# A change to a kernel

A Trainium2 kernel in raw Bass. Each change is traced through the code before it is run; then its result is given, and at the end why.

## The inputs

From the reference program:

~~~python
D_MODEL = 1024
BATCH = 1
SEQ = 512
DEPTH = 2
N_A_LAYERS = DEPTH // 2
N_B_LAYERS = DEPTH - N_A_LAYERS
EPS = 1e-6
CHUNK = 128
A_WIDTH = 2 * D_MODEL
A_GROUP_WIDTH = 256
A_GROUPS = A_WIDTH // A_GROUP_WIDTH
HEAD_DIM = 128
DILATED_GROUPS = ((128, 1), (512, 4), (2048, 16))
N_GROUPS = len(DILATED_GROUPS)
Q_HEADS_PER_GROUP = D_MODEL // HEAD_DIM
KV_HEADS_PER_GROUP = 2
Q_PER_KV = Q_HEADS_PER_GROUP // KV_HEADS_PER_GROUP
N_Q_HEADS = N_GROUPS * Q_HEADS_PER_GROUP
N_KV_HEADS = N_GROUPS * KV_HEADS_PER_GROUP
B_WIDTH = Q_HEADS_PER_GROUP * HEAD_DIM
BAND = 128
DEPTH_2 = 1
HEAD_DIM_2 = 64
FOX_HEADS = 8
DIFF_HEADS = 4
FOX_WIDTH = FOX_HEADS * HEAD_DIM_2
DIFF_WIDTH = DIFF_HEADS * 2 * HEAD_DIM_2
MIX_WIDTH = FOX_WIDTH + DIFF_WIDTH
IN_WIDTH = 3 * FOX_WIDTH + FOX_HEADS + 3 * DIFF_WIDTH
D_FF = ((8 * D_MODEL // 3 + 255) // 256) * 256
BLOCK_Q = 128
_drawn_inputs = setup_inputs
def setup_inputs(seed=0):
    out = dict(first_inputs(seed))
    for name, value in second_inputs(seed + 1).items():
        if name != "x":
            out[name + "_2"] = value
    return out
def setup_inputs(seed=0):
    import zlib
    import numpy as np
    out = dict(_drawn_inputs(seed))
    spreads = {}
    factors = {'a_ada_b': 8.0,
     'a_norm_g': 4.894,
     'a_sgu_g': 8.0,
     'a_b_spatial': 8.0,
     'kv_ada_b': 8.0,
     'kv_norm_g': 8.0,
     'k_norm_g': 8.0,
     'b_ada_b': 8.0,
     'b_norm_g': 8.0,
     'b_q_norm_g': 8.0,
     'ln1_g_2': 42.424,
     'ln2_g_2': 42.761,
     'b_f_2': 192.487,
     'fox_qk_g_2': 59.235,
     'diff_qk_g_2': 64.0,
     'diff_lam_2': 3.196,
     'diff_norm_g_2': 200.0}
    for name, (base, spread) in spreads.items():
        noise = np.random.default_rng([zlib.crc32(name.encode()), seed]).standard_normal(out[name].shape)
        drawn = base * np.exp(spread * noise) if base else spread * noise
        out[name] = __import__('jax').numpy.asarray(drawn.astype(out[name].dtype))
    for name, factor in factors.items():
        out[name] = (out[name] * factor).astype(out[name].dtype)
    return out
~~~

## The kernel

This version passes the check below. Parts that the changes do not touch are left out, as marked.

~~~python
import math
import numpy as np
import concourse.bass as bass
from concourse import mybir
from concourse.alu_op_type import AluOpType as ALU
F32 = mybir.dt.float32
F32R = mybir.dt.float32r
ACT = mybir.ActivationFunctionType
AX = mybir.AxisListType.X
P = 128
TOK = 512
TB = TOK // P
# ... lines 13 to 38 left out
ROWS = [("whole", w) for w in range(W_GU1 + FF_GROUPS[0][2])]
for group, (first, count, whole) in enumerate(FF_GROUPS):
# ... lines 41 to 113 left out
def program(nc, d):
    base = 16512
    top = [base]
    def at(name, shape, off, dt=F32):
        return nc.alloc_sbuf_tensor_at(name, shape, dt, offset=off)
# ... lines 119 to 226 left out
    qk = [[at(f"qk{s}_{n}", [P, TOK], big + (4 * s + n) * 2 * KB) for n in range(4)] for s in range(2)]
# ... lines 228 to 230 left out
    c_rows = [at(f"c_rows{kind}", [P, 4, TOK], big + (24 + 16 * kind) * KB) for kind in range(2)]
    c_row = [c_rows[n % 2][:, n // 2, :] for n in range(8)]
    c_masked = [at(f"c_masked{n}", [P, TOK], big + (32 + 16 * (n % 2) + 2 * (n // 2)) * KB) for n in range(8)]
    cum_dram = nc.dram_tensor("cum_rows", (8, TOK), F32, kind="Internal").ap()
    sq_hi_2, sq_lo_2 = at("sq_hi_2", [P, TOK], T[2], F32R), at("sq_lo_2", [P, TOK], up + 70 * KB, F32R)
    s_2 = [at(f"s_2{s}", [P, 2, TOK], off) for s, off in enumerate((up + 56 * KB, up + 60 * KB, off_blocks))]
# ... lines 237 to 270 left out
    G = [nc.alloc_psum_tensor(f"acc{n}", [P, TOK], F32) for n in range(4)]
# ... lines 272 to 317 left out
    qk2_done, s2_freed, max2_part, exp2_done = sem("qk2_done"), sem("s2_freed"), sem("max2_part"), sem("exp2_done")
    inv2_done, p2_ready, turn2_done, pt2_done, pv2_done = sem("inv2_done"), sem("p2_ready"), sem("turn2_done"), sem("pt2_done"), sem("pv2_done")
# ... lines 320 to 334 left out
    UNITS2 = [(kind, qb) for qb in range(TB) for kind in (2, 0, 1)]
# ... lines 336 to 364 left out
    TURNS = [[(0, P), (1, 0), (1, P), (2, 0)], [(2, P), (3, 0), (3, P)]]
    TURNS += [[(c, lo) for c in pair for lo in (2 * P, 3 * P)] for pair in ((0, 1), (2, 3))]
    def s_reads(u):
        before = sum(2 if kind == 2 else 1 for kind, qb in UNITS2[:u])
        return before, before % 2
    block = nc.Block()
    with block:
        @block.sync
        def _(sp):
# ... lines 374 to 418 left out
            def first_load(half):
                for par in range(2):
                    part = slice(1024 * half, 1024 * half + 1024)
# ... lines 422 to 476 left out
            def tail_load(n):
                used = FF_GROUPS[2][1] * 256 if n >= ROW_OF["whole", W_DOWN[2]] else 2048
                src = weights[bass.ds(n, 1), :, 0:used].rearrange("a p n -> p (a n)")
                kind, before = ROWS[n - 2]
                if kind == "whole":
# ... lines 482 to 492 left out
        def _(pool):
# ... lines 494 to 510 left out
            for e in range(2):
                if e:
                    pool.wait_ge(half_ready, 1)
                part = slice(64 * e, 64 * e + 64)
# ... lines 515 to 537 left out
        def _(act):
# ... lines 539 to 591 left out
            def v_chunk(u, par, first=False):
                n = 2 * u + par - W_V
                for hb in range(2):
                    act.wait_ge(mm_done, 4 * u + 2 * par + hb + 1)
                    if first:
# ... lines 597 to 682 left out
            def head(n, p, mho, attend, project):
# ... lines 684 to 694 left out
                def exps(c):
                    act.wait_ge(max_done, 4 * m + c + 1)
                    lo = P if c == 0 else 0
                    nc.scalar.activation(s_b[c][:, lo:256], s_b[c][:, lo:256], ACT.Exp, bias=row_stat[:, 0, 0, c:c + 1],
# ... lines 699 to 704 left out
                def turn_copy(m, c):
                    act.wait_ge(turn_done, 4 * m + c + 1)
                    ge(act, pv_done, 4 * m + c - 1)
                    width = P * len(TURNS[c])
                    nc.scalar.activation(p_t[c % 2][:, 0:width], (T0, T1)[c % 2][:, 0:width], ACT.Copy).then_inc(pt_act, 1)
# ... lines 710 to 747 left out
            head(0, 0, None, False, True)
            head(1, 1, None, True, True)
            head(2, 0, 0, True, True)
            with act.Fori(2, QH // 2) as i:
                head(2 * i - 1, 1, i - 2, True, True)
                head(2 * i, 0, i - 1, True, True)
            head(QH - 1, 1, QH // 2 - 2, True, True)
            head(QH, 0, QH // 2 - 1, True, False)
# ... lines 756 to 794 left out
            def turn2_copy(n):
                act.wait_ge(turn2_done, n + 1)
                width = (UNITS2[n % 12][1] + 1) * P
                nc.scalar.activation(pt_2[n % 3][:, 0:width], T0[:, 0:width], ACT.Copy).then_inc(pt2_done, 1)
# ... lines 799 to 809 left out
            def spread_load():
                act.wait_ge(cum_stored, 16)
                for kind in range(2):
                    rows = cum_dram.rearrange("(a k) t -> k a t", k=2)[kind]
                    act.dma_start(c_rows[kind][:, :, :], rows.partition_broadcast(P)).then_inc(c_row_loaded, 16)
# ... lines 815 to 823 left out
            for t in range(1, 5):
# ... lines 825 to 827 left out
                for u in range(12):
# ... lines 829 to 835 left out
                    kind, qb = UNITS2[u]
                    width = (qb + 1) * P
                    sets = 2 if kind == 2 else 1
                    act.wait_ge(s2_freed, 16 * a + s_reads(u)[0] + sets)
                    for e in range(sets):
                        ex = nc.scalar.activation(s_2[n % 3][:, e, 0:width], s_2[n % 3][:, e, 0:width], ACT.Exp, scale=-1.0,
# ... lines 842 to 959 left out
            for group, (first, count, whole) in enumerate(FF_GROUPS):
# ... lines 961 to 992 left out
        def _(dve):
# ... lines 994 to 997 left out
            def to_lo(u, par, used=2048):
                dve.wait_ge(hi_done, 2 * u + par - 1)
                ge(dve, lo_done, 2 * u + par - 2)
                hi, lo = weights_at(u, par)
                nc.vector.tensor_tensor(lo[:, 0:used], w_raw[par][:, 0:used], f32(hi[:, 0:used]), ALU.subtract).then_inc(lo_done, 1)
            def to_lo_half(u, par, half):
                dve.wait_ge(hi_done, 2 * u + par - 1)
                dve.wait_ge(lo_done, 2 * u + par - 2)
                part = slice(1024 * half, 1024 * half + 1024)
# ... lines 1007 to 1022 left out
            def add_bias(lo, hi):
                dve.wait_ge(ada_done, hi - FIRST_MODS)
                nc.vector.tensor_tensor(mods[:, lo:hi], mods[:, lo:hi], mod_bias[:, lo:hi], ALU.add).then_inc(mods_ready, 1)
# ... lines 1026 to 1036 left out
            def square_rest(n, hi, full, lo):
                dve.wait_ge(qsq_ready, n)
                nc.vector.tensor_tensor(lo[:, :], full[:, :], f32(hi[:, :]), ALU.subtract).then_inc(qlo_ready, 1)
# ... lines 1040 to 1054 left out
            def x_norm(k, e, first):
# ... lines 1056 to 1061 left out
                dve.wait_ge(hx_start, first + 1)
# ... lines 1063 to 1065 left out
            def h_rest(e, kt, shift, dilate, h=(h_hi, h_lo)):
                dve.wait_ge(hhi_done, 8 * e + kt + 1)
                src, hi, lo = hx[kt % 2][:, :], f32(h[0][:, kt, :]), h[1][:, kt, :]
                if dilate:
                    src, hi, lo = dilated(src), four(hi), four(lo)
                stt(lo, src, mods[:, shift + kt:shift + kt + 1], hi, ALU.add, ALU.subtract).then_inc(hlo_done, 1)
# ... lines 1072 to 1080 left out
            def x_rest(i, m, dilate=False):
                dve.wait_ge(xghi_done, 8 * i + m + 1)
                if dilate:
                    src, hi, lo = dilated(x[:, m, :]), four(f32(h_hi[:, m, :])), four(h_lo[:, m, :])
                else:
                    src, hi, lo = x[:, m, :], f32(xg_hi[:, m, :]), xg_lo[m][:, :]
                stt(lo, src, gscale[:, m:m + 1], hi, ALU.mult, ALU.subtract).then_inc(xglo_done, 1)
# ... lines 1088 to 1097 left out
            def rescale(n, acc, mm, dilate=False):
                dve.wait_ge(mm_done, mm)
# ... lines 1100 to 1103 left out
            def update_x(m, acc, gate, mm, n, dilate=False):
                dve.wait_ge(mm_done, mm)
                xm = dilated(x[:, m, :]) if dilate else x[:, m, :]
                stt(xm, four(acc) if dilate else acc, mods[:, bass.ds(m + gate, 1)], xm, ALU.mult, ALU.add).then_inc(acc_freed, n)
            def up_unit(kt):
# ... lines 1109 to 1113 left out
                pair = slice(2 * kt, 2 * kt + 2)
# ... lines 1115 to 1272 left out
            def head(n, p, mh, mho, attend, project):
# ... lines 1274 to 1276 left out
                first = attend and isinstance(n, int) and n == 1
                later = 0 if first else 1
# ... lines 1279 to 1283 left out
                def z_divide(part, parts):
                    dve.wait_ge(z_part, 2 * n - 1 + later)
                    s = slice(TOK // parts * part, TOK // parts * (part + 1))
# ... lines 1287 to 1291 left out
                def logits(c):
# ... lines 1293 to 1298 left out
                    lo = P if c == 0 else 0
                    stt(s_b[c][:, lo:256], bias_blocks[:, lo:256], slope(0), bank[:, lo:256], ALU.mult, ALU.add)
                    for g in (1, 2):
                        s = slice(P * (g + 1), P * (g + 2))
# ... lines 1303 to 1336 left out
                def weigh(side, c):
                    lo, hi = (P if c == 0 else 0, 256) if side == 0 else (256, TOK)
                    return nc.vector.tensor_scalar(s_b[c][:, lo:hi], s_b[c][:, lo:hi], row_weight[:, 4 * side + c:4 * side + c + 1], None, ALU.mult)
# ... lines 1340 to 1353 left out
                if attend:
# ... lines 1355 to 1359 left out
                    if project:
                        z_divide(0, 2 if first else 1)
                if project:
                    q_rest(0)
                if first:
# ... lines 1365 to 1367 left out
                if project:
                    if not first:
# ... lines 1370 to 1377 left out
                if attend:
# ... lines 1379 to 1382 left out
                    if first:
                        z_divide(1, 2)
                    if project:
                        z_gate(2 if first else 1)
# ... lines 1387 to 1410 left out
                    z_gate(2)
                    dve.wait_ge(acc_freed, 2 * W_OUTB - 16)
            head(0, 0, None, None, False, True)
            head(1, 1, 0, None, True, True)
            head(2, 0, 0, 0, True, True)
            with dve.Fori(2, QH // 2) as i:
                head(2 * i - 1, 1, i - 1, i - 2, True, True)
                head(2 * i, 0, i - 1, i - 1, True, True)
            head(QH - 1, 1, QH // 2 - 1, QH // 2 - 2, True, True)
            head(QH, 0, QH // 2 - 1, QH // 2 - 1, True, False)
            head_output(QH + 1, 1)
            head_rest(QH + 1, 1, QH // 2 - 1)
            gain(3, SCALE_1, G_LN1, 2)
            shift_split(1, SHIFT_1)
            nc.vector.memset(gate_one[:, :], 1.0).then_inc(fgate_dve, 1)
            for c in range(4):
                w = W_OUTB + c
                if c == 3:
                    dve.wait_ge(wfhi_done, 1)
                    nc.vector.tensor_tensor(wf_lo[:, :, 0:8], wf_raw[:, :, :], f32(wf_hi[:, :, 0:8]), ALU.subtract).then_inc(wflo_done, 1)
                for half in range(2):
                    update_x(2 * c + half, G[2 * (w % 2) + half][:, :], GATE_B, 2 * w + half + 1, 1, True)
                    if 0 < 2 * c + half < KT - 1:
                        x_rest(1, 2 * c + half - 1)
                if c < 3:
                    to_lo(*divmod(w + 2, 2))
            x_rest(1, KT - 2)
            u, par = divmod(W_Q2 + 1, 2)
            hi, lo = weights_at(u, par)
            dve.wait_ge(gate_hi_half, 1)
            ge(dve, lo_done, 2 * u + par - 2)
            nc.vector.tensor_tensor(lo[:, 0:1024], w_raw[par][:, 0:1024], f32(hi[:, 0:1024]), ALU.subtract)
            dve.wait_ge(hi_done, 2 * u + par - 1)
            nc.vector.tensor_tensor(lo[:, 1024:2048], w_raw[par][:, 1024:2048], f32(hi[:, 1024:2048]), ALU.subtract).then_inc(lo_done, 1)
            x_rest(1, KT - 1)
            x_norm(N_X2, 3, 1)
            h_split(3, SHIFT_1, False)
            shift_sum(1, 1)
            rescale(2, G[0][:, :], 2 * W_Q2 + 1)
            square_rest(31, sq_hi_2, sq[0], sq_lo_2)
            dve.wait_ge(fgate_act, 1)
            nc.vector.tensor_scalar(gate_min[:, :], T0[0:8, :], bf_col[:, :], 0.0, ALU.add, ALU.min).then_inc(fgate_dve, 1)
            dve.wait_ge(bias_ready, 2)
            dve.wait_ge(acc_freed, 2 * W_Q2 - 15)
            shifted(qk[0][0][:, :], pre[2][:, :], w_shift[:, 0:1], gains[:, 1:2], 3)
            to_lo(*divmod(W_Q2 + 2, 2))
            scale_first(norm2(0, 0), qk[0][0][:, :], qk[0][0][:, :], 1.0)
            newton(norm2(0, 0), 64)
            square_rest(32, sq_hi_2, sq[0], sq_lo_2)
            scale_last(norm2(0, 0), qk[0][0][:, :])
            dve.wait_ge(fgate_act, 3)
            dve.wait_ge(fgate_dve, 2)
            nc.vector.tensor_tensor(gate_log[:, :], gate_ln[:, :], gate_min[:, :], ALU.subtract).then_inc(fgate_dve, 1)
            dve.wait_ge(fgate_dve, 3)
            nc.vector.tensor_tensor_scan(cum[:, :], gate_one[:, :], gate_log[:, :], 0.0, ALU.mult, ALU.add).then_inc(fgate_dve, 1)
            def fox_rest(a):
                dve.wait_ge(mhi_done, 2 * a + 1)
                nc.vector.tensor_tensor(m_lo[:, a, :], AD[:, :], f32(m_hi[:, a, :]), ALU.subtract).then_inc(mlo_done, 1)
            def diff_first(a):
                scale_first(norm_d(a), d_out[:, :], T1[:, :], gains[:, 5:6]).then_inc(diff_freed, 1)
            def diff_last(a):
                newton(norm_d(a), P)
                scale_last(norm_d(a), d_out[:, :])
            def rest2(k):
                square_rest(k - N_2 + 31, sq_hi_2, sq[0], sq_lo_2)
            def diff_rest(a):
                dve.wait_ge(mhi_done, 2 * a + 2)
                nc.vector.tensor_tensor(m_lo[:, 4 + a, :], d_out[:, :], f32(m_hi[:, 4 + a, :]), ALU.subtract).then_inc(mlo_done, 1)
            def least(out, score, bias, start, value):
                return nc.vector.tensor_tensor_reduce(out, score, bias, -1.0, start, ALU.add, ALU.min, value)
            def mask_rows(a):
                mask = consts[:, K_MASK:K_MASK + P].unsqueeze(1).broadcast_to([P, TB, P])
                for kind in range(2):
                    nc.vector.tensor_tensor(c_masked[2 * a + kind][:, :].rearrange("p (b k) -> p b k", b=TB),
                                            c_row[2 * a + kind].rearrange("p (b k) -> p b k", b=TB), mask, ALU.add)\
                        .then_inc(c_masked_done, 1)
            def logits2(n):
                a, u = divmod(n, 12)
                kind, qb = UNITS2[u]
                width = (qb + 1) * P
# ... lines 1491 to 1497 stand in the diff
                    for e in range(2):
# ... lines 1499 to 1505 stand in the diff
                        start = stat2[:, 0, n % 2, 1:2]
                        least(s[:, below], score[:, below], c_row[head][:, below], FAR, start).then_inc(max2_part, 1)
                    dve.wait_ge(c_masked_done, head + 1)
                    if qb > 0:
                        dve.wait_ge(max2_part, 6 * a + sum(1 for k, b in UNITS2[:u + 1] if k < 2 and b > 0))
                    least(s[:, own], score[:, own], c_masked[head][:, own], start, stat2[:, 0, n % 2, 0:1]).then_inc(s2_freed, 1)
            def weights2(n):
                a, u = divmod(n, 12)
                kind, qb = UNITS2[u]
                width = (qb + 1) * P
                sets = 2 if kind == 2 else 1
                dve.wait_ge(exp2_done, n + 1)
                i0 = 20 * a + u + sum(2 for e in UNITS2[:u] if e[0] == 2)
                nc.vector.reciprocal(stat2[:, 2, n % 2, 0:sets], stat2[:, 1, n % 2, 0:sets]).then_inc(inv2_done, 1)
                dve.wait_ge(inv2_done, i0 + 1)
                p1 = s_2[n % 3][:, 0, 0:width]
                if kind < 2:
                    nc.vector.tensor_scalar(p1, p1, stat2[:, 2, n % 2, 0:1], None, ALU.mult).then_inc(p2_ready, 1)
                else:
                    nc.vector.tensor_scalar(p1, p1, stat2[:, 2, n % 2, 0:1], None, ALU.mult).then_inc(inv2_done, 1)
                    nc.vector.tensor_tensor(lam_inv[:, 0:1], stat2[:, 2, n % 2, 1:2], neg_lam[:, :], ALU.mult).then_inc(inv2_done, 1)
                    dve.wait_ge(inv2_done, i0 + 3)
                    stt(p1, s_2[n % 3][:, 1, 0:width], lam_inv[:, 0:1], p1, ALU.mult, ALU.add).then_inc(p2_ready, 1)
            def head_normed(mi, bank):
                scale_first(norm2(0, mi), qk[0][mi][:, :], bank[:, :], gains[:, 1 + mi:2 + mi]).then_inc(acc_freed, 1)
                if mi == 2:
                    rest2(norm2(0, 3))
                newton(norm2(0, mi), 64)
                scale_last(norm2(0, mi), qk[0][mi][:, :])
            def v2_copy(t, half):
                dve.wait_ge(mm_done, 2 * (W_Q2 + 3 * t) + half + 5)
                nc.vector.tensor_copy(v_2[t % 2][:, 2 * half:2 * half + 2, :], G[half][:, :].rearrange("p (t n) -> p t n", t=2))\
                    .then_inc(acc_freed, 1)
            head_normed(1, G[1])
            rest2(norm2(0, 2))
            to_lo(*divmod(W_Q2 + 3, 2))
            head_normed(2, G[2])
            head_normed(3, G[3])
            for half in range(2):
                v2_copy(0, half)
            dve.wait_ge(c_row_loaded, 32)
            mask_rows(0)
            for t in range(1, 5):
                w0 = W_Q2 + 3 * t
                a = t - 1
                project = t < 4
                for u in range(13):
                    n = 12 * a + u
                    if not project and u == 1:
                        rest2(norm_d(a - 1))
                    if u < 12:
                        logits2(n)
                        if project and u in (4, 6, 8):
                            rest2(norm2(t, u // 2 - 1))
                        if n >= 1:
                            weights2(n - 1)
                    if project and a >= 1 and u == 0:
                        rest2(norm_d(a - 1))
                    if project and u == 2:
                        rest2(norm2(t, 0))
                    if project and u == 10:
                        dve.wait_ge(s2_freed, 16 * a + s_reads(10)[0])
                        nc.vector.tensor_scalar(consts[:, K_DIST:K_DIST + TOK], consts[:, K_DIST:K_DIST + TOK], SLOPES_D[t] / SLOPES_D[a], None,
                                                ALU.mult).then_inc(dist_scaled, 1)
                        mask_rows(t)
                    if project and u in (2, 12):
                        to_lo(*divmod(w0 + (1 if u == 2 else 3), 2))
                    if a >= 1 and u == (1 if project else 2):
                        diff_first(a - 1)
                    if a >= 1 and u == (1 if project else 5):
                        diff_last(a - 1)
                    if a >= 1 and project and u == 4:
                        fox_rest(a - 1)
                    if a >= 1 and u == (4 if project else 8):
                        diff_rest(a - 1)
                    if project and u in (3, 5, 7, 9):
                        mi = u // 2 - 1
                        kn, tile = norm2(t, mi), qk[t % 2][mi][:, :]
                        scale_first(kn, tile, G[mi % 2][:, :], gains[:, 1 + mi:2 + mi]).then_inc(acc_freed, 1)
                        newton(kn, 64)
# ... lines 1586 to 1710 left out
            for group, (first, count, whole) in enumerate(FF_GROUPS):
# ... lines 1712 to 1759 left out
        def _(pe):
            def mm(out, lhsT, rhs, start, stop):
                return nc.tensor.matmul(out, lhsT, rhs, start=start, stop=stop)
            def split(out, parts, n, pieces):
                for kt in pieces:
                    a_hi, a_lo, b_hi, b_lo = parts(kt)
                    mm(out, a_hi, b_hi, kt == 0, False)
                    mm(out, a_hi, b_lo, False, False)
                    last = mm(out, a_lo, b_hi, False, kt == n - 1)
                return last
            def columns(out, par, half, kts, hi, lo_kt, pieces=None):
# ... lines 1771 to 1773 left out
                for kt in pieces or range(kts):
                    a_hi, a_lo = wh[:, kt, P * half:P * half + P], wl[:, kt, P * half:P * half + P]
                    mm(out, a_hi, hi[:, kt, :], kt == 0, False)
                    mm(out, a_hi, lo_kt(kt), False, False)
                    last = mm(out, a_lo, hi[:, kt, :], False, kt == kts - 1)
# ... lines 1779 to 1781 left out
            def rows(out, par, t, lo, n, pieces=range(KT), h=(h_hi, h_lo), w=(wv_hi, wv_lo)):
                wh = w[0][par][:, :].rearrange("p (k n) -> p k n", k=KT)
                wl = w[1][par][:, :].rearrange("p (k n) -> p k n", k=KT)
                s = slice(P * t, P * t + P)
                return split(out, lambda kt: (h[0][:, kt, s], h[1][:, kt, s], wh[:, kt, lo:lo + n], wl[:, kt, lo:lo + n]), KT, pieces)
# ... lines 1787 to 1790 left out
            def add_squares(k, norm, sq=sq):
                pe.wait_ge(sq_added, 6 * k + 6)
                pe.wait_ge(newton_done, norm)
                mm(NB[:, :], ones, sq_sum[:, :], True, False)
                pe.wait_ge(sq_ready, 8 * k + 8)
                mm(NB[:, :], ones, sq[1][:, :], False, True).then_inc(sum_done, 1)
            def xg_lo_of(m):
                return xg_lo[m][:, :]
            def shift_bias(i, par, halves, kts):
# ... lines 1800 to 1802 left out
                for kt in kts:
                    for half in range(halves):
                        s, out = slice(P * half, P * half + P), AD[:, 2 * half:2 * half + 2]
                        mm(out, wh[:, kt, s], sh_pair[:, kt, :], (kt, half) == (0, 0), False)
                        last = mm(out, wl[:, kt, s], sh_pair[:, kt, :], False, (kt, half) == (KT - 1, halves - 1))
# ... lines 1808 to 1823 left out
            def stay_busy(n):
                for _ in range(n):
                    mm(AD[:, :], idle[:, 0:P], idle[:, :], True, True)
            pe.wait_ge(one_ready, 1)
            pe.wait_ge(c_loaded, 16)
            for n in range(2):
                mm(G[n][:, :], one_row[:, :], c_in[:, TOK * n:TOK * n + TOK], True, True).then_inc(c_spread_in, 1)
# ... lines 1831 to 1833 left out
            for i in range(KT // 2):
                pe.wait_ge(sq_added, (1, 2, 4, 6)[i])
                last = mm(NB[:, :], ones, sq_first[2 * i][:, :], i == 0, i == KT // 2 - 1)
            last.then_inc(sum_done, 1)
            stay_busy(16)
            def v_pair(u, first=False):
                for par in range(2):
                    chunk_ready(u, par)
                    for hb in range(2):
                        ge(pe, v_gelu_done, 4 * u + 2 * par + hb - 3)
                        for t in range(2):
                            if first and (par, hb, t) == (0, 0, 0):
                                last = rows_late(G[0][:, 0:256], 0, 0, 256)
                                mm(G[0][:, 256:352], ones_r[:, :], ones_r[:, 0:96], True, True)
# ... lines 1848 to 1851 left out
            for kt in range(KT):
# ... lines 1853 to 1855 left out
                for par in range(2):
                    for t in range(TB):
                        last = mm(FIRST_V[par][t][:, 0:256], h_full[:, kt, P * t:P * t + P], w_first[par][:, kt, :], kt == 0, kt == KT - 1)
                        if kt == KT - 1 and t % 2 == 1:
                            last.then_inc(mm_done, 1)
            def rows_late(out, par, t, n):
                wh = wv_hi[par][:, :].rearrange("p (k n) -> p k n", k=KT)
                wl = wv_lo[par][:, :].rearrange("p (k n) -> p k n", k=KT)
                s = slice(P * t, P * t + P)
                for kt in range(KT):
                    mm(out, h_hi[:, kt, s], wh[:, kt, 0:n], kt == 0, False)
                    mm(out, h_hi[:, kt, s], wl[:, kt, 0:n], False, False)
                for kt in range(KT):
                    h_ready(0, kt)
                    last = mm(out, h_lo[:, kt, s], wh[:, kt, 0:n], False, kt == KT - 1)
# ... lines 1871 to 1874 left out
            def uz_pair(u):
                jj = 2 * u - W_UZ
                for par in range(2):
# ... lines 1878 to 1887 left out
                    for c in range(TB):
                        mixed_c = mm((T0, T1)[par][:, P * c:P * c + P], v_stage[par][:, c, :], ws_t[:, u - W_UZ // 2, :], True, True)
# ... lines 1890 to 1894 left out
            def out_a(u, first=False):
                for par in range(2):
# ... lines 1897 to 1899 left out
                    for piece in (range(KT), range(KT, AT - 2), range(AT - 2, AT)):
                        if first and par == 0:
# ... lines 1902 to 1909 left out
            def sum_squares(k, n, lhs, hi, lo):
                pe.wait_ge(qlo_ready, n)
                pe.wait_ge(newton_done, k)
                mm(NB[:, :], lhs[:, :], hi[:, :], True, False)
                mm(NB[:, :], lhs[:, :], lo[:, :], False, True).then_inc(sum_done, 1)
# ... lines 1915 to 1958 left out
            def head(n, p, attend, project, prior):
# ... lines 1960 to 1963 left out
                def piece(mi):
# ... lines 1965 to 1972 left out
                    first = isinstance(n, int) and n == 0
# ... lines 1974 to 1979 left out
                    for i, kts in enumerate(parts):
                        if first and mi == 0:
# ... lines 1982 to 1995 left out
                def scores(c):
# ... lines 1997 to 2001 left out
                    s = slice(P * c, P * c + P)
                    for b in (c - 1, c):
                        if b >= 0:
                            lo = P * (b - c + 1)
                            mm(bank[:, lo:lo + P], q_n[q][0][:, s], natural(k_t[:, q, :], b), True, True)
                    mm(bank[:, 256:384], q_n[q][1][:, s], k_t[:, 2 + q, s], True, True)
                    mm(bank[:, 384:512], q_n[q][2][:, s], k_t[:, 4 + q, s], True, True).then_inc(qk_done, 1)
                def spread_stats():
                    pe.wait_ge(apart_done, m + 1)
                    mm(T1[:, 0:64], spread, row_apart[:, :, :].rearrange("p c n -> p (c n)"), True, True).then_inc(spread_done, 1)
                def turn(c):
# ... lines 2013 to 2015 left out
                    for b, (tile, lo) in enumerate(TURNS[c]):
                        turned = nc.tensor.transpose((T0, T1)[c % 2][:, P * b:P * b + P], s_b[tile][:, lo:lo + P], ident)
# ... lines 2018 to 2040 left out
                    turn(1)
                if project:
                    piece(3)
                else:
                    early_output(1, (2, 6), 6)
                if attend:
                    if prior:
                        pe.wait_ge(head_out, m)
                    values(m, q, 0)
                    values(m, q, 1)
                    turn(2)
                    turn(3)
                if not project:
                    early_output(1, (3,), 7)
                    early_output(0, (3,), 7)
            def values(m, q, c):
                if isinstance(m, int) and (m, c) == (0, 0):
                    pe.wait_ge(v_placed, 16 * 16)
                pe.wait_ge(pt_act, 4 * m + c + 1)
                for n, (tile, lo) in enumerate(TURNS[c]):
                    weights = p_t[c % 2][:, P * n:P * n + P]
                    if c < 2:
                        last = mm(natural(AD[:, :], tile), v_b[:, tile - 1 + lo // P, P * q:P * q + P], weights, (c, n) == (0, 0), False)
                    else:
                        g = lo // P - 1
                        last = mm(AD[:, P * tile:P * tile + P], v_b[:, tile, P * (2 * g + q):P * (2 * g + q + 1)], weights, False, (c, n) == (3, 3))
                last.then_inc(pv_done, 1)
            def yb_lo_of(kt):
                return yb_lo[:, kt, :]
            def early_output(half, kts, heads):
                chunk_ready(*divmod(W_OUTB, 2))
                if half == 0:
                    pe.wait_ge(acc_freed, 2 * W_OUTB - 17)
                else:
                    pe.wait_ge(z_freed, QH)
                pe.wait_ge(yblo_done, heads)
                columns(G[half][:, :], W_OUTB % 2, half, KT, yb_hi, yb_lo_of, kts)
            head(0, 0, False, True, False)
            head(1, 1, True, True, False)
            head(2, 0, True, True, True)
            with pe.Fori(2, QH // 2) as i:
                head(2 * i - 1, 1, True, True, True)
                head(2 * i, 0, True, True, True)
            head(QH - 1, 1, True, True, True)
            head(QH, 0, True, False, True)
            values(QH - 1, 1, 2)
            values(QH - 1, 1, 3)
            def output(w0, hi, lo_kt, lo_made, rest, early, between=None):
                late = tuple(kt for kt in range(KT) if kt not in early)
                for c, kts in ((1, early), *((0, (kt,)) for kt in rest), (1, late), (2, range(KT)), (3, range(KT))):
                    w = w0 + c
                    if between and c == 1 and kts is early:
                        pe.wait_ge(lo_half_done, 1)
                    else:
                        chunk_ready(*divmod(w, 2))
                    if c == 0:
                        pe.wait_ge(lo_made, KT - len(rest) + rest.index(kts[0]) + 1)
                    for half in range(2):
                        if c >= 2:
                            pe.wait_ge(acc_freed, 2 * w + half - 19)
                        if between and c == 1 and kts is early and half == 0:
                            columns(G[2 * (w % 2) + half][:, :], w % 2, half, KT, hi, lo_kt, kts[:2])
                            between()
                            chunk_ready(*divmod(w, 2))
                            last = columns(G[2 * (w % 2) + half][:, :], w % 2, half, KT, hi, lo_kt, kts[2:])
                        else:
                            last = columns(G[2 * (w % 2) + half][:, :], w % 2, half, KT, hi, lo_kt, kts)
                        if kts is not early and KT - 1 in kts:
                            last.then_inc(mm_done, 1)
            pe.wait_ge(s_freed, 4 * QH)
            output(W_OUTB, yb_hi, yb_lo_of, yblo_done, (7,), (0, 4))
            raw_chunk(1, W_Q2, 1, xg_hi, xg_lo_of, 2 * W_Q2 - 17, 2, N_X2)
            def head_squares(k, lhs):
                sum_squares(k, k - N_2 + 31, lhs, sq_hi_2, sq_lo_2)
            pe.wait_ge(wflo_done, 1)
            pe.wait_ge(half_ready, 2)
            pe.wait_ge(acc_freed, 2 * W_Q2 - 16)
            for kt in range(KT):
                h_ready(3, kt)
                gates = split(T0[:, :], lambda kt: (wf_hi[:, kt, :], wf_lo[:, kt, :], h_hi[:, kt, :], h_lo[:, kt, :]), KT, (kt,))
# ... lines 2121 to 2140 stand in the diff
                for b in range(UNITS2[n % 12][1] + 1):
                    turned = nc.tensor.transpose(T0[:, P * b:P * b + P], s_2[n % 3][:, 0, P * b:P * b + P], ident)
                turned.then_inc(turn2_done, 1)
            def values2(n):
                a, u = divmod(n, 12)
                kind, qb = UNITS2[u]
                if kind == 0:
                    return
                pe.wait_ge(pt2_done, n + 1)
                if u == 2:
                    ge(pe, mlo_done, 2 * a - 1)
                if u == 0:
                    pe.wait_ge(acc_freed, 2 * (W_Q2 + 3 * a) - 10)
                    if a > 0:
                        pe.wait_ge(diff_freed, a)
                q = slice(P * qb, P * qb + P)
                for b in range(qb + 1):
                    s = slice(P * b, P * b + P)
                    if kind == 2:
                        last = mm(T1[:, q], v_2[a % 2][:, b, P:2 * P], pt_2[n % 3][:, s], b == 0, b == qb)
                    else:
                        for e in range(2):
                            half = slice(64 * e, 64 * e + 64)
                            last = mm(AD[half, q], v_2[a % 2][:, b, half], pt_2[(n - 1 + e) % 3][:, s], b == 0, b == qb)
                last.then_inc(pv2_done, 1 if kind == 2 else 2)
            def m_lo_of(kt):
                return m_lo[:, kt, :]
            for mi in (2, 3):
                pe.wait_ge(lo_done, W_Q2)
                for kt in range(KT):
                    last = columns(G[mi][:, :], (W_Q2 + 1) % 2, mi % 2, KT, h_hi, h_lo_of, (kt,))
                    if kt == 1:
                        head_squares(norm2(0, mi - 2), half_r)
                last.then_inc(mm_done, 1)
            pe.wait_ge(lo_done, W_Q2 + 1)
            for mi in (4, 5):
                pe.wait_ge(acc_freed, 2 * W_Q2 + mi - 19)
                for tb in range(2):
                    if (mi, tb) == (5, 0):
                        rows(G[1][:, 0:256], W_Q2 % 2, 2, 0, 256, range(4))
                        head_squares(norm2(0, 3), half_r)
                        last = rows(G[1][:, 0:256], W_Q2 % 2, 2, 0, 256, range(4, KT))
                    else:
                        last = rows(G[mi % 2][:, 256 * tb:256 * tb + 256], W_Q2 % 2, 2 * (mi - 4) + tb, 0, 256)
                    if (mi, tb) == (4, 0):
                        head_squares(norm2(0, 2), half_r)
                last.then_inc(mm_done, 1)
            for t in range(1, 5):
                w0 = W_Q2 + 3 * t
                a = t - 1
                project = t < 4
                for u in range(12):
                    n = 12 * a + u
                    if u == 0:
                        pe.wait_ge(acc_freed, 2 * w0 - 18)
                        pe.wait_ge(rstd_done, norm2(a, 3) + 1)
                    if 3 < n <= 36 and u % 3 == 0:
                        values2(n - 4)
                    if project or u < 2:
                        scores2(n)
                    if n >= 2:
                        turn2(n - 2)
                    if not project and u in (2, 5, 6, 8, 9):
                        scores2(n + 1)
                    if n >= 3 and not (project and u % 3 == 2):
                        values2(n - 3)
                    if not project and u == 3:
                        scores2(n + 1)
                    if project:
                        mi, w = u // 2, w0 + u // 4
                        par = w % 2
                        if u % 4 == 0:
                            pe.wait_ge(lo_done, w - 1)
                        if u == 10 or (u % 2 == 0 and mi < 5):
                            pe.wait_ge(acc_freed, 2 * w0 + mi - 17)
                        for part in range(2):
                            if mi < 4:
                                kt0 = 4 * (u % 2) + 2 * part
                                last = columns(G[mi % 2][:, :], par, mi % 2, KT, h_hi, h_lo_of, (kt0, kt0 + 1))
                            else:
# ... lines 2221 to 2303 left out
            for group, (first, count, whole) in enumerate(FF_GROUPS):
# ... lines 2305 to 2325 left out
                done = first + count
# ... lines 2327 to 2349 left out
def layout(inputs):
# ... lines 2351 to 2358 left out
    def span(w, lo, n=256):
        chunks.append([w[:, :, lo:lo + n]])
    def pair(wa, a, wb, b):
        chunks.append([wa[:, :, a:a + P], wb[:, :, b:b + P]])
    def gate_up(f):
        cols = slice(P * f, P * f + P)
# ... lines 2365 to 2388 left out
    for first, count, whole in FF_GROUPS:
        for f in range(first, first + whole):
            pair(w_gate, P * f, w_up, P * f)
        for f in range(first + whole, first + count):
            gate_up(f)
        for c in range(4):
            span(w_down[:, first:first + count], 256 * c)
# ... lines 2396 to 2409 left out
    arrays.update(weights=weights, ada=np.stack(ada[FIRST_MODS:]), ada_first=ada_first, vecs=np.concatenate(rows, axis=0).T, tiles=tiles, blocks=blocks,
                  x=src["x"][0].T.reshape(KT, P, TOK).transpose(1, 0, 2),
                  spatial=src["a_w_spatial"][0].transpose(2, 0, 1), forget=w_in_2[:, :, 1536:1544])
    return {f"in_{name}": np.ascontiguousarray(a) for name, a in arrays.items()}
def kernel(**inputs):
# ... lines 2415 to 2418 left out
    d = {n[3:]: nc.dram_tensor(n, a.shape, mybir.dt.from_np(a.dtype), kind="ExternalInput").ap() for n, a in arrays.items()}
    d["out"] = nc.dram_tensor("out", (P, KT, TOK), F32, kind="ExternalOutput").ap()
# ... lines 2421 to 2423 left out
~~~

## The check

Each version is built for the chip and then run in the instruction-level simulator with its race detector on. The run must end, and the outputs must be finite and agree with the reference within bounds. A version can fail by a data race, a semaphore race, a deadlock, NaN or inf, wrong values, a read of memory that it has not written, or a refusal by the build. The simulator fills memory that was never written with NaN and refuses most reads of bytes that still belong to an earlier tile. The race detector takes semaphore waits and drains, with what follows from them, as order. Queue order serves between TensorE's matmuls and transposes, except in the row-tile case below; on another engine it does not order a compute instruction's write after an earlier compute instruction's read, whatever the distance. It also counts as data races, when nothing orders them, two engines on one PSUM bank and 32-partition quadrant, reads included; two matmuls from different row tiles of one tiling mode into one bank and quadrant; and two Pool instructions in which different Q7 cores both read or both write the same 16 partitions, the cores being counted from each operand's start partition. A wait on an engine's compute instruction covers its earlier compute instructions. Most reads of SBUF or PSUM bytes last written under another tensor's name are refused, padding included.

## Change 1, to the kernel above

~~~diff
--- before.py
+++ after.py
@@ -1491,7 +1491,7 @@
                 before, first = s_reads(u)
                 sets = 2 if kind == 2 else 1
                 dve.wait_ge(qk2_done, n + 1)
-                if kind == 1 and n > 2:
+                if n > 2:
                     dve.wait_ge(turn2_done, n - 2)
                 if kind == 2:
                     dve.wait_ge(dist_scaled, a)
@@ -1499,7 +1499,8 @@
                         least(s_2[n % 3][:, e, 0:width], G[2 + (first + e) % 2][:, 0:width], consts[:, K_DIST + TOK - width:K_DIST + TOK],
                               FAR, stat2[:, 0, n % 2, e:e + 1]).then_inc(s2_freed, 1)
                 else:
-                    s, score, head = s_2[n % 3][:, 0, :], G[2 + first], 2 * a + kind
+                    lo = 256 if qb < 2 else 0
+                    s, score, head = s_2[n % 3][:, 0, :], G[2 + first][:, lo:lo + width], 2 * a + kind
                     below, own = slice(0, width - P), slice(width - P, width)
                     start = FAR
                     if qb > 0:
@@ -2121,20 +2122,28 @@
                 last = columns(G[1][:, :], W_Q2 % 2, 1, KT, h_hi, h_lo_of, (kt,))
             gates.then_inc(fg_done, 1)
             last.then_inc(mm_done, 1)
+            def score2(a, kind, qb, e, lo):
+                half, width = slice(64 * e, 64 * e + 64), (qb + 1) * P
+                return mm(G[2 + e][:, lo:lo + width], qk[a % 2][kind][half, P * qb:P * qb + P], qk[a % 2][kind + 1][half, 0:width], True, True)
             def scores2(n):
                 a, u = divmod(n, 12)
                 kind, qb = UNITS2[u]
-                if kind == 1:
+                if kind == 1 or (kind == 0 and qb < 2):
                     return
                 before, first = s_reads(u)
                 for e in range(2):
                     if 16 * a + before + e >= 2:
                         pe.wait_ge(s2_freed, 16 * a + before + e - 1)
-                    half = slice(64 * e, 64 * e + 64)
-                    score = mm(G[2 + e][:, 0:(qb + 1) * P], qk[a % 2][kind][half, P * qb:P * qb + P], qk[a % 2][kind + 1][half, 0:(qb + 1) * P],
-                               True, True)
-                    if kind == 0 or e == 1:
-                        score.then_inc(qk2_done, 1)
+                    if qb < 2:
+                        score2(a, 0, qb, e, 256)
+                    else:
+                        score = score2(a, kind, qb, e, 0)
+                        if kind == 0 or e == 1:
+                            score.then_inc(qk2_done, 1)
+                if qb < 2:
+                    for e in range(2):
+                        score = score2(a, 2, qb, e, 0)
+                    score.then_inc(qk2_done, 3)
             def turn2(n):
                 pe.wait_ge(p2_ready, n + 1)
                 ge(pe, pt2_done, n)
~~~

### Trace

1. The diff, hunk by hunk.
 - `logits2`: the wait `turn2_done >= n - 2` now applies to every n > 2, not only to kind 1.
 - `logits2`, kinds 0 and 1: `lo = 256 if qb < 2 else 0`, and `score` becomes `G[2 + first][:, lo:lo + width]`.
 - PE: new helper `score2(a, kind, qb, e, lo)`. For qb < 2, `scores2` returns on kind 0, and its kind 2 call writes four products: kind 0 into columns 256 up of G[2] and G[3], then kind 2 into columns 0 up. `qk2_done` then rises by 3 at once.

2. Numbering. `UNITS2` gives u = 0,1,2 as kinds 2,0,1 at qb 0, u = 3,4,5 at qb 1, and so on. `s_reads` gives before = 0,2,3 | 4,6,7 | 8,10,11 | 12,14,15, with first = 0,0,1 each time. So kind 2 reads G[2] then G[3], kind 0 reads G[2] and kind 1 reads G[3].

3. Shapes and columns. At qb 0 the width is 128: kind 0 is at 256:384, kind 2 at 0:128. At qb 1 the width is 256: 256:512 and 0:256. Both fit one 2 KiB bank of 512 fp32 and are disjoint. The reader at qb 1 uses `below` = 0:128 and `own` = 128:256 of the sliced view, which is 256:384 and 384:512 of the bank. At qb 2 and 3, lo is 0 on both sides (widths 384 and 512). Indices agree.

4. Operands. The old code took kind 0, half e from `qk[a % 2][0]` and `[1]`; `score2(a, 0, qb, e, 256)` takes the same. Kind 2 takes `[2]` and `[3]`. Are tiles 0 and 1 ready at u = 0, one trip earlier than before? PE waits there for `rstd_done >= norm2(a, 3) + 1`, the last of the four norms on VectorE, and a wait covers that engine's earlier instructions. The two earlier tiles are covered. They are overwritten only under the other parity t % 2.

5. Four matmuls with `start=True` in two banks: does a later start spoil the earlier product? The Trainium skill's PSUM page says that `first_mm` clears the written bits of the bank, not the data, and none of these products is accumulated onto. The kind 0 values stay.

6. Row tiles. Half 0 occupies rows 0 to 63, half 1 rows 64 to 127. `G[2 + e]` ties half e to bank e in both column ranges, so no bank receives two row tiles. Kind 0 and kind 2 in one bank come from the same row tile, where queue order serves.

7. Bank reuse, waits `s2_freed >= 16a + before + e - 1`.
 - a = 0, u = 0: no wait from this line, as before; the `acc_freed` wait of u = 0 stands ahead of both banks.
 - a = 0, u = 3: e = 0 waits for 3, meaning kind 2's two reads and kind 0's read, the last one of G[2]. e = 1 waits for 4, kind 1's read of G[3].
 - u = 6: 7 and 8, the same for qb 1. u = 7 (kind 0, qb 2): 9 and 10.
 - a = 1, u = 0: 15 and 16, all reads of tile 0.
 The later kind 2 writes follow both waits. VectorE touches neither bank until `qk2_done` rises on the very last product. No collision between PE and VectorE is left open.

8. `qk2_done` counts. Old: 1, then 2 for the pair. New at qb < 2: 3 on one matmul; at qb >= 2: 1, then 1 and 1. After u = 0 the value is 3, after u = 3 it is 6, after u = 6 it is 7, after u = 7 it is 9. Readers need n + 1 = 1,2,3 | 4,5,6 | 7 | 8,9. At n = 12 the value before is 12 and the need is 13, so it waits for the new products. Only TensorE increments it, in queue order. The increment on the e = 1 product covers the earlier e = 0 ones, as it did for kind 2.

9. Did the moved increment carry another ordering? Formerly kind 0 at n was issued behind `turn2(n - 3)`, which protects `s_2[n % 3]`. For n = 4 the score is now issued on trip 3, ahead of `turn2(1)`. The new wait asks `turn2_done >= 2`, which is `turn2(1)` complete. For n = 1 the buffer has no previous turn; for n = 13 the wait is 11, `turn2(10)`. The overwrite is closed.

10. Same-engine write-after-read on VectorE. `weights2(n)` writes `stat2[:, 2, n % 2, :]`, last read in `weights2(n - 2)`. Before it, `logits2(n + 1)` has waited for `turn2_done >= n - 1`; `turn2(n - 2)` itself waited for `p2_ready >= n - 1`. With n = 3 that is `turn2(1)`, following the read in `weights2(1)`. Set 1 of `s_2`, read in `weights2(n)` for kind 2, is rewritten at n + 3 under the wait `turn2_done >= n + 1`. `stat2[:, 0, ...]` is guarded by `exp2_done` in `weights2(n - 2)`, ahead of `logits2(n)`. All ordered.

11. Side work at u = 1 and u = 4. Previously `logits2` at u = 1 implied that PE had finished `values2` of the last kind 2 unit, whose T1 `diff_first` reads. Now it implies only `turn2` of trip 0. `diff_first` uses the norm of T1 through `scale_first`, whose wait is left out. `rest2(norm_d(a - 1))` at u = 0 waits for `qsq_ready`, the squares of that same T1 data, so T1's products precede it by data flow. At u = 4, `fox_rest` waits for `mhi_done >= 2a + 1` in its own argument, a copy of the finished AD. The later AD overwrite waits for `mlo_done`. Neither rests on `qk2_done`.

12. Can the wider wait deadlock? VectorE at `logits2(n)` needs `turn2(n - 3)`, issued in PE trip n - 1. That needs `p2_ready >= n - 2`, given by `weights2(n - 3)`, earlier on VectorE, and any `scores2(n - 1)` before it needs reads up to n - 2 only. In the last tile `scores2(3)` on trip 2 needs `s2_freed >= 52`, from `logits2(38)`, which needs `turn2(35)` of trip 37 (u = 1), already issued. `scores2(4)` on trip 3 returns; `scores2(6)` and `scores2(7)` come after `turn2(3)` and `turn2(4)`. Projection waits keep their place. No cycle.

13. Weighing. The riskiest new access is VectorE's write of `s_2[n % 3]` for kind 0 at qb 1, whose score is now issued before `turn2(n - 3)`; `dve.wait_ge(turn2_done, n - 2)` under `if n > 2` closes it. The double occupancy of G[2] and G[3] is closed by `s2_freed` values that already count every read of each bank. The hidden body of `scale_first` leaves small doubt. The forecast is a pass.

Verdict before the run: it passes the check (chance of passing: 90 in 100).

### Result

The version passed the check. It also gave the right result on a Trainium2 chip.

## Why change 1 passed

A near version failed with a data race:

~~~text
RaceCondition: Single-core race (core 0)
WRITE(s_21_201) without proper synchronization with prior op READ(s_21_201) which is PE instruction #4029, but this WRITE is only synchronized with PE instructions through #4028.
Prior Instruction I-10041 :  PE Matmult wait:S[pt2_done]>=1 out=[dt.float32@turn0_set:[[512, 128], [1, 128]]] in=[dt.float32@consts_71_set:[[920, 128], [1, 128]], dt.float32@s_21_201_set:[[1024, 128], [1, 128]]] start_tensor_calc=True stop_tensor_calc=True is_transpose=True tile_size=(128, 128) tile_position=(0, 0)  update:S[turn2_done]++1
[cut]
~~~

From that version to this one:

~~~diff
--- before.py
+++ after.py
@@ -1492,5 +1492,5 @@
                 sets = 2 if kind == 2 else 1
                 dve.wait_ge(qk2_done, n + 1)
-                if kind == 1 and n > 2:
+                if n > 2:
                     dve.wait_ge(turn2_done, n - 2)
                 if kind == 2:
~~~

The weak point is VectorE's overwrite of `s_2[n % 3]` for kind 0 at qb 1. With n = 4, `logits2(4)` writes the buffer that `turn2(1)` transposes. PE now issues the kind 0 product inside `scores2(3)`, and `qk2_done` then goes from 3 to 6, so `qk2_done >= 5` is met on trip 3 before `turn2(1)`, which stands after `scores2(3)` on that trip. In the kernel before the change, `scores2(4)` ran on trip 4, behind `turn2(1)`, so `qk2_done` itself ordered the write.

`if n > 2:` with `dve.wait_ge(turn2_done, n - 2)` restores the order: at n = 4 it asks for 2, the completion of `turn2(1)`.

The near version differs only in keeping `if kind == 1 and n > 2`. Its message names the read as I-10041, a PE transpose of `s_21` that waits `pt2_done>=1` and increments `turn2_done`. `ge(pe, pt2_done, n)` makes that `turn2(1)`. The write is synchronized only through #4028, one short of the transpose #4029. The message does not print the writing instruction; likely it is the first `least` of `logits2(4)`. The rule, a write after another engine's read needs a wait that covers it, comes from the message and the check.

The trace in hindsight. The forecast was right. Step 9 decided it: the moved increment dropped the order behind `turn2(1)`, and the wider wait returns it; the near version's message confirms exactly this pair. Recounted and sound: `qk2_done` 3, 6, 7, 9 and 12 per tile; `s2_freed` 3 and 4 at u = 3; 52 from `logits2(38)`; `turn2(35)` on trip 37. Step 11 rests in part on left-out lines, ScalarE's squares of T1 and the wait in `scale_first`. The pass settles that doubt for the checker, as it does the shared-bank use in step 7 and the deadlock question in step 12. The chip run gave the right result.

To carry over. When a matmul and its semaphore increment are issued earlier, list the later PE reads that the old increment also followed, such as transposes of a rotating buffer. Check that each overwrite on another engine now has its own wait covering that read.
